# A change to a kernel

A Trainium2 kernel in raw Bass for eight cores. Each change is traced through the code before it is run; then its result is given, and at the end why.

## The inputs

From the reference program:

~~~python
D_MODEL = 1024
BATCH = 8
SEQ = 2048
DEPTH = 1
DEC_BATCH = 128
DEC_SEQ = 8
PAST_LEN = 16384
PAGE_SIZE = 128
D_CONV = D_MODEL
CONV_WIDTH = 3
POOL_WINDOWS = (2, 4, 8, 16)
N_POOL_GROUPS = len(POOL_WINDOWS)
D_POOL = D_MODEL
POOL_GROUP = D_POOL // N_POOL_GROUPS
POOL_BUF = max(POOL_WINDOWS) - 1
D_FF = 4 * D_MODEL
D_IN_ALL = 3 * D_CONV + D_POOL + 2 * D_MODEL
EPS = 1e-6
kernel_name = "gated_conv_pool_hybrid_step"
def setup_inputs(seed: int = 0) -> dict:
    key = jax.random.key(seed)
    ks = jax.random.split(key, 16)
    n = jax.random.normal
    f32 = jnp.float32
    return {
        "x_prompt": n(ks[0], (BATCH, SEQ, D_MODEL), f32),
        "x_sample": n(ks[1], (DEC_BATCH, DEC_SEQ, D_MODEL), f32),
        "state_conv": n(ks[2], (DEPTH, DEC_BATCH, CONV_WIDTH - 1, D_CONV), f32),
        "state_pool": n(ks[3], (DEPTH, DEC_BATCH, POOL_BUF, D_POOL), f32),
        "g_pre_mix": 1.0 + 0.05 * n(ks[4], (DEPTH, D_MODEL), f32),
        "w_in": n(ks[5], (DEPTH, D_MODEL, D_IN_ALL), f32) * D_MODEL ** -0.5,
        "b_gate": 0.1 * n(ks[6], (DEPTH, 2 * D_MODEL), f32),
        "w_conv": n(ks[7], (DEPTH, CONV_WIDTH, D_CONV), f32) * CONV_WIDTH ** -0.5,
        "w_out_conv": n(ks[8], (DEPTH, D_CONV, D_MODEL), f32) * D_CONV ** -0.5,
        "w_pool_group": n(ks[9], (DEPTH, N_POOL_GROUPS, POOL_GROUP, POOL_GROUP), f32) * POOL_GROUP ** -0.5,
        "pool_scale": 1.0 + 0.05 * n(ks[10], (DEPTH, D_POOL), f32),
        "w_o": n(ks[11], (DEPTH, D_MODEL, D_MODEL), f32) * D_MODEL ** -0.5,
        "g_post_mix": 1.0 + 0.05 * n(ks[12], (DEPTH, D_MODEL), f32),
        "g_pre_mlp": 1.0 + 0.05 * n(ks[13], (DEPTH, D_MODEL), f32),
        "w_up": n(ks[14], (DEPTH, D_MODEL, D_FF), f32) * D_MODEL ** -0.5,
        "w_down": n(ks[15], (DEPTH, D_FF, D_MODEL), f32) * D_FF ** -0.5,
        "g_post_mlp": 1.0 + 0.05 * n(jax.random.fold_in(key, 99), (DEPTH, D_MODEL), f32),
    }
~~~

## The kernel

This version passes the check below. Parts that the changes do not touch are left out, as marked.

~~~python
import numpy as np
from contextlib import ExitStack
import concourse.bass as bass
import concourse.mybir as mybir
from concourse.bass_utils import run_bass_kernel_spmd
F32 = mybir.dt.float32
BF16 = mybir.dt.bfloat16
ALU = mybir.AluOpType
AF = mybir.ActivationFunctionType
SZ = {F32: 4, BF16: 2}
D = 1024
KC = 8
EPS = 1e-6
NCORES = 8
POOL_W = (2, 4, 8, 16)
NP = 2048
NT = 17
TGS = [(0, 512, "p"), (512, 512, "p"), (1024, 512, "p"), (1536, 512, "p"), (2048, 128, "s")]
HTG = [(0, 1), (2, 3, 4)]
HBASE = [0, 1024]
XN_POOL = frozenset(range(1, 8))
NSTAT = 63
O_H = 0
O_A = 34816
O_PL = O_A + 18432
O_T = O_PL + 9216
O_SPT = O_T + 24832
O_M = O_SPT + 7680
O_S = O_M + 18432
AR_BYTES = 210112
NCH = 33
O_W = 138432
LOW = 8
O_WPG = O_W + NCH * 2048
SLOT = {}
for _j in range(8):
    for _c in range(3):
        SLOT[("a", 0, _j, _c)] = 8 + 3 * _j + _c
for _j, _s in enumerate((17, 20, 23, 26, 29, 16, 19, 22)):
# ... lines 40 to 45 left out
def half_of(tg):
    return 0 if tg < 2 else 1
def conv_no(j, tg):
    return 2 * j + tg if tg < 2 else 16 + 3 * j + (tg - 2)
def mix_no(m, tg):
    return 2 * m + tg if tg < 2 else 16 + 3 * m + (tg - 2)
def tile_group(i):
    return i // 4
def program_order():
    s = []
    def weights(*keys):
        for key in keys:
            s.append(("w", key))
    def sums_up(half, b):
        s.append(("ws", half, b))
    s.append(("setup",))
    for i in range(4):
        s.append(("xload", i))
    weights(*[("a", 0, 0, c) for c in range(3)], ("a", 0, 1, 0), ("a", 0, 1, 1))
    s.append(("warm", 22))
    s.append(("xnorm", 0))
    s.append(("xnorm", 1))
    weights(("a", 0, 1, 2), ("a", 0, 2, 0))
    s.append(("xtr", 0))
    s.append(("xnorm", 2))
    weights(("a", 0, 2, 1), ("a", 0, 2, 2))
    for i in range(4, 8):
        s.append(("xload", i))
    s.append(("xtr", 1))
    s.append(("xnorm", 3))
    s.append(("xtr", 2))
    s.append(("cbanks", ((0, 0),)))
    for lo, c in ((0, 0), (128, 0), (256, 0), (0, 1)):
        s.append(("cmm", 0, 0, lo, lo + 128, (c,)))
    s.append(("xtr", 3))
    s.append(("cmm", 0, 0, 128, 256, (1,)))
    s.append(("cmm", 0, 0, 256, 384, (1,)))
    for q in range(4):
        s.append(("cmm", 0, 0, 128 * q, 128 * q + 128, (2,) if q < 3 else (0, 1, 2)))
    s.append(("cew", 0, 0))
    s.append(("cbanks", ((1, 0),)))
    s.append(("cmm", 1, 0, 0, 512, (0, 1, 2)))
    s.append(("xnorm", 4))
    s.append(("cew", 1, 0))
    s.append(("xnorm", 5))
    weights(*[("a", 0, 3, c) for c in range(3)])
    for i in range(8, 11):
        s.append(("xload", i))
    s.append(("cbanks", ((2, 0),)))
    s.append(("cmm", 2, 0, 0, 512, (0, 1, 2)))
    s.append(("xtr", 4))
    s.append(("xtr", 5))
    s.append(("xnorm", 6))
    s.append(("cew", 2, 0))
    s.append(("xnorm", 7))
    weights(*[("a", 0, j, c) for j in range(4, 8) for c in range(3)])
    s.append(("wpg",))
    s.append(("cbanks", ((0, 1), (1, 1))))
    for q in range(4):
        for j in range(2):
            s.append(("cmm", j, 1, 128 * q, 128 * q + 128, (0, 1, 2)))
        if q < 2:
            s.append(("xtr", 6 + q))
    s.append(("cew", 0, 1))
    s.append(("cew", 1, 1))
    def conv(j, tg):
        s.append(("cbanks", ((j, tg),)))
        s.append(("cmm", j, tg, 0, TGS[tg][1], (0, 1, 2)))
        s.append(("cew", j, tg))
    weights(("u", 0, 0), ("m", 0, 0))
    conv(2, 1)
    ahead = {0: [("u", 0, 1)], 2: [("m", 0, 1)], 4: [("m", 0, 2), ("u", 0, 2)], 6: [("m", 0, 3)], 8: [("m", 0, 4)]}
    for n, (j, tg) in enumerate((j, tg) for j in range(3, 8) for tg in (0, 1)):
        weights(*ahead.get(n, ()))
        if n < 9:
            s.append(("xnorm", 8 + n))
            if 11 + n < NT:
                s.append(("xload", 11 + n))
        conv(j, tg)
        if n > 0:
            s.append(("xtr", 7 + n))
        if n == 1:
            s.append(("late_setup",))
    weights(("u", 0, 3))
    s.append(("b0_loads",))
    for i in range(3):
        s.append(("xr", i))
    for j in range(2):
        for tg in HTG[0]:
# ... lines 135 to 138 left out
        for tg in HTG[0]:
# ... lines 140 to 146 left out
        for tg in HTG[1]:
# ... lines 148 to 156 left out
        for tg in HTG[1]:
# ... lines 158 to 163 left out
        for tg in HTG[1]:
# ... lines 165 to 246 left out
        for key in ((1, 3), (3, 0), (3, 1), (3, 2), (3, 3)) if half == 1 else ():
# ... lines 248 to 264 left out
class Banks:
    def __init__(self):
        self.now = 0
        self.rest = [0] * 8
        self.held = set()
        self.freed = [()] * 8
        self.of = {}
        self.wait = {}
    def touch(self, b):
        self.now += 1
        self.rest[b] = self.now
    def take(self, key, after, hold=False):
        b = min((i for i in range(8) if i not in self.held), key=lambda i: self.rest[i])
        self.give(key, b, after)
        if hold:
            self.held.add(b)
    def take_pair(self, key, after):
        b = min(range(0, 8, 2), key=lambda i: max(self.rest[i], self.rest[i + 1]))
        self.give(key, b, after)
        self.give(key + (1,), b + 1, after)
    def give(self, key, b, after):
        self.touch(b)
        self.of[key], self.wait[key] = b, self.freed[b]
        self.freed[b] = after
    def end(self, *keys):
        for key in keys:
            self.held.discard(self.of[key])
            self.touch(self.of[key])
def plan_banks(order):
    B = Banks()
    for u in order:
        kind, a = u[0], u[1:]
        if kind == "warm":
            B.take(("warm",), ())
        elif kind == "xtr":
            B.take(("xtr", a[0]), (("evT", a[0]),))
            B.end(("xtr", a[0]))
        elif kind == "cbanks":
            for j, tg in a[0]:
                for c, end in enumerate(("xv", "z", "Ap")):
                    B.take(("conv", j, tg, c), ((end, conv_no(j, tg)),))
        elif kind == "cew":
            B.end(*[("conv", a[0], a[1], c) for c in (0, 1, 2)])
        elif kind == "u":
            B.take(("u",) + a, (("uc",) + a,))
            B.end(("u",) + a)
        elif kind == "m":
            for c, end in enumerate(("sig", "sig", "mA", "mB")):
                B.take(("m",) + a + (c,), ((end, mix_no(*a), c) if c < 2 else (end, mix_no(*a)),))
            B.end(*[("m",) + a + (c,) for c in range(4)])
        elif kind == "mixout":
            B.take_pair(("o", a[0]), (("mixn", a[0]),))
        elif kind == "first":
            B.end(("o", a[0]), ("o", a[0], 1))
        elif kind == "new":
            half, b, part = a
            for e in range(2):
                n = 2 * b + e
                if part == 1:
# ... lines 324 to 368 left out
def prod(xs):
    r = 1
    for x in xs:
        r *= int(x)
    return r
class Events:
    def __init__(self, nc, stack, known):
        self.nc, self.stack, self.known = nc, stack, known
        self.sems, self.count, self.value = {}, {}, {}
    def sem(self, name):
        if name not in self.sems:
            self.sems[name] = self.stack.enter_context(self.nc.semaphore(name))
        return self.sems[name]
    def up(self, name, by, event):
        self.count[name] = self.count.get(name, 0) + by
        self.value[event] = (name, self.count[name])
        return self.sem(name), by
    def tick(self, engine, *event):
        return self.up(engine + "_done", 1, event)
    def land(self, buffer, *event):
        return self.up("dma_" + buffer, 16, event)
    def at(self, *event):
        name, value = self.known[event] if self.known is not None else ("pe_done", 1)
        return self.sem(name), value
class Waiter:
    def __init__(self, eng):
        self.eng = eng
        self.seen = {}
    def wait_ge(self, sem, value):
        if self.seen.get(sem.name, 0) < value:
            self.seen[sem.name] = value
            self.eng.wait_ge(sem, value)
def view(t, boff, dt, shape):
    n = prod(shape)
    e0 = boff // 2
    ap = t[:, e0:e0 + n * SZ[dt] // 2]
    if dt != BF16:
        ap = ap.bitcast(dt)
    if len(shape) == 2:
        ap = ap.rearrange("p (a b) -> p a b", b=shape[1])
    elif len(shape) == 3:
        ap = ap.rearrange("p (a b c) -> p a b c", b=shape[1], c=shape[2])
    return ap
def write_program(nc, known):
    def din(name, shape):
        return nc.dram_tensor(name, list(shape), F32, kind="ExternalInput").ap()
    def dout(name, shape):
        return nc.dram_tensor(name, list(shape), F32, kind="ExternalOutput").ap()
# ... lines 417 to 438 left out
    x1_d = nc.dram_tensor("x1_d", [NT, 128, D], F32, kind="Internal").ap()
    def x_rows(i):
        return x_p[i * 128:(i + 1) * 128, :] if i < 16 else x_s[:, :]
    def y_rows(i):
        return y_p[i * 128:(i + 1) * 128, :] if i < 16 else y_s[:, :]
    def to_all(v):
        return bass.AP(v.tensor, 0, [[0, 128], [1, D]])
    stack = ExitStack()
    with stack:
        sb = lambda name, shape, dt: stack.enter_context(nc.sbuf_tensor(name, shape, dt))
        AR = sb("AR", [128, AR_BYTES // 2], BF16)
        IDB = sb("IDB", [128, 128], BF16)
        CS = sb("CS", [128, 72], F32)
        STAT = sb("STAT", [128, 64], F32)
        ZO = sb("ZO", [128, KC, 2], F32)
        UO = sb("UO", [128, KC, 15], F32)
        SCT = sb("SCT", [128, KC, 32], F32)
        FAC = sb("FAC", [128, 5, 16], F32)
        PS = stack.enter_context(nc.psum_tensor("PS", [128, 8, 512], F32))
        EV = Events(nc, stack, known)
        at, tick, land = EV.at, EV.tick, EV.land
        ORDER = program_order()
        BANK = plan_banks(ORDER)
        def arv(off, dt, shape):
            return view(AR, off, dt, shape)
        HH = [arv(O_H, BF16, [KC, 1024]), arv(O_H + 16384, BF16, [KC, 1152])]
        WPG = arv(O_WPG, BF16, [4, 2, 256])
        def hk(k, a, b):
            h = 0 if a < 1024 else 1
            return HH[h][:, k, a - HBASE[h]:b - HBASE[h]]
        def h_tile(i):
            h = 0 if i < 8 else 1
            l = i * 128 - HBASE[h]
            return HH[h][:, :, l:l + 128]
# ... lines 473 to 475 left out
        C_BG, C_WC, C_PS, C_GM, C_EPS = 0, 16, 40, 48, 64
        def cs(col, n=1):
            return CS[:, col:col + n]
        stat_col = {}
        def stat(*key):
            if key not in stat_col:
                stat_col[key] = len(stat_col) % NSTAT
            return STAT[:, stat_col[key]:stat_col[key] + 1]
# ... lines 484 to 499 left out
        def bank(*key):
            return PS[:, BANK.of[key], :]
        def pair(*key):
            return bass.AP(PS, BANK.of[key] * 512, [[4096, 128], [1, D]])
        XS = [arv(O_M + i * 4096, F32, [D]) for i in range(11)]
        Z = [arv(O_T + i * 4112, F32, [1028]) for i in range(2)]
        ZX = arv(O_SPT, F32, [1028])
        ZSX = [arv(O_T + 8224 + i * 640, F32, [16, 10]) for i in range(2)]
        XV = [arv(O_T + 9504 + i * 2048, F32, [512]) for i in range(2)]
        TCV = [arv(O_T + 13600 + i * 2048, F32, [512]) for i in range(2)]
        XN = [arv(O_T + 17696 + i * 2048, BF16, [D]) for i in range(3)]
        UC = [arv(O_T + i * 2112, F32, [527]) for i in range(3)]
        S1 = [arv(O_T + 6336 + i * 2048, F32, [512]) for i in range(2)]
        S2 = [arv(O_T + 10432 + i * 2048, F32, [512]) for i in range(2)]
        USX = [arv(O_T + 14528 + i * 1472, F32, [16, 23]) for i in range(2)]
        TMPC = arv(O_T + 17472, F32, [16])
        PB = arv(O_T + 17536, F32, [527])
        QB = arv(O_T + 19648, F32, [527])
        PSX = arv(O_T + 21760, F32, [16, 23])
        QSX = arv(O_T + 23232, F32, [16, 23])
        SPT = arv(O_SPT, F32, [KC, 240])
        IDF = arv(O_T + 9504, F32, [128])
        o = O_S + 5376
        GPM = arv(o + 16384, F32, [D])
        GPL = arv(o + 20480, F32, [D])
        XR = [[o + i * 4096 for i in range(3)],
              [143360, 147456, 76992, 81088, 85184, 55296, 38912, 47104, 63488]]
        MT = [[o + 12288, O_S], [68800, O_S]]
        HN = [[o + 24576 + i * 2048 for i in range(5)], [89280, 91328, 72896, 74944]]
        def xr(i):
            return arv(XR[0][i % 3] if i < 8 else XR[1][i - 8], F32, [D])
        def mt(i, dt):
            return arv(MT[i // 8 if i < 16 else 1][i % 2], dt, [D])
        def hn_slot(i):
            return i % 5 if i < 8 else i % 4
        def hn(i):
            return arv(HN[0 if i < 8 else 1][hn_slot(i)], BF16, [D])
        def conv_w(h, j, c):
            off = SLOT[("a", 0, j, c)] if h == 0 else SLOT[("a", 1, j)] + c
            return arv(O_W + off * 2048, BF16, [KC, 128])
        def w_chunk(key, c):
            return arv(O_W + (SLOT[key] + c) * 2048, BF16, [KC, 128])
        def w_out(nh):
            return arv(O_W + SLOT[("o", nh)] * 2048, BF16, [KC, 512])
        def w_rows(key):
            if key[0] == "a":
                return (w_a[key[2]][:, key[3]:key[3] + 1, :], 1) if key[1] == 0 else (w_a[key[2]], 3)
            if key[0] == "u":
                return w_u[key[2]], 2
            if key[0] == "m":
                return w_m[key[2]], 3
            return w_o[key[1]], 4
        W0, W1, W2, W3 = (144576 + i * 16384 for i in range(4))
        O_Y = 100352
        LAY = [
# ... lines 555 to 565 left out
        GPO = arv(0, F32, [D])
        XL = (4096, 8192, 12288, 43008, 47104, 75776, 79872, 38912,
              8192, 43008, 47104, 75776, 79872, 34816, 38912, 67584, 4096)
        SMT = arv(12288, F32, [D])
        SA = arv(133120, BF16, [32, 128])
        JUNK = arv(141312, BF16, [D])
        HF = [slice(0, 512), slice(512, 1024)]
        def act_at(u, q, n=1):
            return arv(O_A + (u // 8) * 32768 + q * 8192 + (u % 8) * 1024, BF16, [n * 512])
        def hq(half, q):
            return HH[half][:, 4 * (q // 2):4 * (q // 2) + 4, (q % 2) * 512:(q % 2) * 512 + 512]
        def ts_at(half, i):
            return arv(LAY[half]["ts"] + i * 4096, BF16, [4, 512])
        def up_raw(half, b, i):
            L = LAY[half]
            return arv(L["raw"][b % 3] + i * 2048 if i < 3 else L["a22"][b % 4], BF16, [8, 128])
        def up_sum(half, b, i):
            L = LAY[half]
            if i == 1:
                return up_raw(half, b, 2) if L["s1"] is None else arv(L["s1"][b % 2], BF16, [8, 128])
            return arv(L["ws"][b % 2][i - 2], BF16, [8, 128])
        def ubuf(half, kind, n):
            base, turns = {"p": (0, 2), "q": (2, 3), "c": (5, 2), "t": (7, 2)}[kind]
            return arv(LAY[half]["u"][base + n % turns], F32, [512])
        def bq(half, q, u, n=1):
            return arv(LAY[half]["b"][q] + u * 1024, BF16, [n * 512])
        def y_at(u, n=1):
            return arv(O_Y + u * 1024, BF16, [n * 512])
        def xl_at(i):
            return arv(XL[i], F32, [D])
        def t1v(half, i, side=None):
            off = LAY[half]["t1"][i]
            return arv(off, F32, [D]) if side is None else arv(off + side * 2048, F32, [512])
        def cr2v(half, i):
            return arv(LAY[half]["cr2"][i], F32, [512])
        def cl2v(half, i):
            return arv(LAY[half]["cl2"][i], F32, [512])
        def z_buffer(j, tg):
            return ZX if (half_of(tg), j) == (0, 2) else Z[j % 2]
        u_prompt = [u[1:] for u in ORDER if u[0] == "u" and TGS[u[2]][2] == "p"]
        u_place = {ju: n for n, ju in enumerate(u_prompt)}
        def uc_buffer(j, tg):
            return UC[u_place[j, tg] % 3]
        def tensor_program(e):
            w = Waiter(e)
            def bank_free(*key):
                for event in BANK.wait[key]:
                    w.wait_ge(*at(*event))
            def conv_products(j, tg, lo, hi, blocks):
                h, c0 = half_of(tg), TGS[tg][0]
                for i in range((c0 + lo) // 128, (c0 + hi + 127) // 128):
                    w.wait_ge(*at("evT", i))
                for c in blocks:
# ... lines 619 to 622 left out
                    for k in range(KC):
                        mm = e.matmul(bank("conv", j, tg, c)[:, lo:hi], wt[:, k, :], hk(k, c0 + lo, c0 + hi),
                                      start=(k == 0), stop=(k == KC - 1))
                    mm.then_inc(*tick("pe", "conv", conv_no(j, tg), c))
            def pool_product(j, tg):
                h, (c0, n, kind) = half_of(tg), TGS[tg]
                bank_free("u", j, tg)
                w.wait_ge(*at("w", ("u", h, j // 2)))
                wt = w_chunk(("u", h, j // 2), j % 2)
                for k in range(KC):
                    mm = e.matmul(bank("u", j, tg)[:, 0:n], wt[:, k, :], hk(k, c0, c0 + n),
                                  start=(k == 0), stop=(k == KC - 1))
                mm.then_inc(*tick("pe", "u", j, tg))
            def mix_products(m, tg):
# ... lines 637 to 646 left out
                bank_free("m", m, tg, 2)
                w.wait_ge(*at("Ap", conv_no(7, tg)))
                for k in range(KC):
                    mm = e.matmul(bank("m", m, tg, 2)[:, 0:n], w_chunk(("m", h, m), 0)[:, k, :],
# ... lines 651 to 659 left out
            def out_product(i):
                l = i * 128 - HBASE[0 if i < 8 else 1]
                w.wait_ge(*at("merge", mix_no(7, tile_group(i))))
                for nh in range(2):
                    bank_free(*(("o", i) + ((1,) if nh else ())))
                    w.wait_ge(*at("w", ("o", nh)))
                    for k in range(KC):
                        mm = e.matmul(PS[:, BANK.of["o", i] + nh, :], mgT[:, k, l:l + 128], w_out(nh)[:, k, :],
                                      start=(k == 0), stop=(k == KC - 1))
                    mm.then_inc(*tick("pe", "mix", i, nh))
            def up_product(b, wt, src, first):
                for k in range(4):
                    mm = e.matmul(PS[:, b, :], wt[:, k, :], src[:, k, :], start=(first and k == 0), stop=(k == 3),
                                  skip_group_check=True)
                return mm
# ... lines 675 to 721 left out
            def up_sample(b):
                bank_free("s", b)
                w.wait_ge(*at("up1", 1, b))
                w.wait_ge(*at("turned", 16))
                for fi in range(4):
                    f, second = fi // 2, fi % 2
                    for k in range(KC):
                        wt = up_raw(1, b, 2 * second + k // 4)
                        mm = e.matmul(bank("s", b)[:, fi * 128:(fi + 1) * 128], wt[:, 4 * f + k % 4, :],
                                      hk(k, 2048, 2176), start=(fi == 0 and k == 0), stop=(k == KC - 1),
                                      skip_group_check=True)
                mm.then_inc(*tick("pe", "Ms", b))
            def down(to, lhs, i, half, q, us, first, end):
                for n in us:
                    mm = e.matmul(PS[:, to, :], lhs(n)[:, i * 128:(i + 1) * 128], bq(half, q, n),
                                  start=(first and n == us[0]), stop=(end and n == us[-1]), skip_group_check=True)
                return mm
            def down_sample(to, odd, q, pc, first, end):
                for n in range(4 * pc, 4 * pc + 4):
                    mm = e.matmul(PS[:, to, :], SA[:, 2 * n + odd, :], bq(1, q, n), start=(first and n == 0),
                                  stop=(end and n == 15))
                return mm
            def acts(q):
                return lambda n: act_at(n, q)
# ... lines 746 to 821 left out
            def down_6(half):
                for pc in range(4):
                    w.wait_ge(*at("b0b", half, pc))
                    w.wait_ge(*at("a0", half, 1))
                    for i in range(4):
                        if pc == 0:
                            w.wait_ge(*at("P1", half, i))
                        mm = down(BANK.of["db", half, i], acts(0), i, half, 0, range(4 * pc, 4 * pc + 4), False, pc == 3)
                        if pc == 3:
                            mm.then_inc(*tick("pe", "D6", half, i))
            def down_7(half):
                w.wait_ge(*at("b1", half, 3))
                w.wait_ge(*at("a2", half, 1))
                for i in range(4):
                    w.wait_ge(*at("C12", half, i))
                    mm = down(BANK.of["db", half, i], acts(2), i, half, 1, range(16), False, True)
                    mm.then_inc(*tick("pe", "D7", half, i))
            def down_4(half):
                w.wait_ge(*at("b2", half, 3))
                w.wait_ge(*at("rq3", half, 15))
                for i in range(4):
                    w.wait_ge(*at("C22", half, i))
                    mm = down(BANK.of["db", half, i], acts(3), i, half, 2, range(16), False, True)
                    mm.then_inc(*tick("pe", "D4", half, i))
# ... lines 846 to 889 left out
        def scalar_program(e):
            w = Waiter(e)
            def square_sum(junk, x, ss, *event):
                e.activation(junk, x, AF.Square, accum_out=ss).then_inc(*tick("act", "sq", *event))
                w.wait_ge(*at("sq", *event))
                e.activation(ss, ss, AF.Sqrt, bias=cs(C_EPS), scale=1.0 / D).then_inc(*tick("act", "root", *event))
            def conv(j, tg):
                h, (c0, n, kind), no = half_of(tg), TGS[tg], conv_no(j, tg)
                l0 = c0 - HBASE[h]
                xv, tcv = XV[no % 2], TCV[no % 2]
                if kind == "p":
                    zb = z_buffer(j, tg)
                    taps, x_v, x_b, t_v = zb[:, l0:l0 + n], xv[:, 0:n], bank("conv", j, tg, 0)[:, 0:n], tcv[:, 0:n]
                    if tg == 2:
                        w.wait_ge(*at("cv2", conv_no(j - 2, 3) if j > 1 else conv_no(7, 1)))
                        e.activation(zb[:, 0:2], ZO[:, j, :], AF.Identity).then_inc(*tick("act", "z_edge", j, tg))
                else:
                    zb = ZSX[j % 2]
                    sw = lambda ap: ap[:, 0:n].rearrange("p (s t) -> p s t", t=8)
                    taps, x_v, x_b, t_v = zb[:, :, 0:8], sw(xv), sw(bank("conv", j, tg, 0)), sw(tcv)
                    if j == 0:
                        w.wait_ge(*at("stc"))
                    if j > 1:
                        w.wait_ge(*at("cv2", conv_no(j - 2, 4)))
                    e.activation(zb[:, :, 0:2], SCT[:, j, :].rearrange("p (s t) -> p s t", t=2),
                                 AF.Identity).then_inc(*tick("act", "z_edge", j, tg))
                if tg == 2 and j == 0:
                    w.wait_ge(*at("merge", mix_no(7, 1)))
                if no > 1:
                    w.wait_ge(*at("z", no - 2))
                w.wait_ge(*at("conv", no, 0))
                e.activation(x_v, x_b, AF.Identity).then_inc(*tick("act", "xv", no))
                w.wait_ge(*at("const"))
                if no > 1:
                    w.wait_ge(*at("Ap", no - 2))
                if tg in (2, 4):
                    w.wait_ge(*at("z_edge", j, tg))
                w.wait_ge(*at("z", no))
                e.activation(t_v, taps, AF.Identity, scale=cs(C_WC + j)).then_inc(*tick("act", "cv0", no))
                if kind == "s":
                    e.activation(SCT[:, j, :].rearrange("p (s t) -> p s t", t=2), zb[:, :, 8:10],
                                 AF.Identity).then_inc(*tick("act", "z_last", j, tg))
                elif tg in (1, 3):
                    e.activation(ZO[:, j, :], zb[:, 1024:1026], AF.Identity).then_inc(*tick("act", "z_last", j, tg))
            def pool(j, tg):
                n, kind = TGS[tg][1:]
                if kind == "p":
# ... lines 937 to 960 left out
            def gates(m, tg):
                n, q = TGS[tg][1], mix_no(m, tg)
                if q > 1:
                    w.wait_ge(*at("merge", q - 2))
                for b, s in ((0, S1), (1, S2)):
                    w.wait_ge(*at("gate", q, b))
                    e.activation(s[q % 2][:, 0:n], bank("m", m, tg, b)[:, 0:n], AF.Sigmoid,
                                 bias=cs(C_BG + 8 * b + m)).then_inc(*tick("act", "sig", q, b))
# ... lines 969 to 991 left out
            def up_c11(half, b):
                for f in range(2):
                    n = 2 * b + f
                    if n > 1:
                        w.wait_ge(*at("rq0", half, n - 2))
                    w.wait_ge(*at("M2", half, n))
                    e.activation(ubuf(half, "p", n), bank("a", half, n),
                                 AF.Relu).then_inc(*tick("act", "c11", half, n))
            def up_c21(half, b):
                for f in range(2):
                    n = 2 * b + f
                    if half == 1 and f == 0:
                        w.wait_ge(*at("sqs", b))
                    if n > 1:
                        w.wait_ge(*at("rq1", half, n - 2))
                    w.wait_ge(*at("M4", half, n))
                    e.activation(ubuf(half, "t", n), bank("b", half, n),
                                 AF.Relu).then_inc(*tick("act", "c21", half, n))
# ... lines 1010 to 1026 left out
            for u in ORDER:
# ... lines 1028 to 1104 left out
                elif kind == "d5":
                    half = a[0]
                    for i in range(4):
# ... lines 1108 to 1113 left out
                        e.activation(JUNK[:, HF[0]], cr2v(half, i), AF.Square,
                                     accum_out=stat("r", half, i)).then_inc(*tick("act", "sq_r", half, i))
                elif kind == "d6":
                    half = a[0]
# ... lines 1118 to 1129 left out
        def vector_program(e):
            w = Waiter(e)
            def reciprocal(ss, root, *event):
                w.wait_ge(*at(root, *event))
                e.reciprocal(ss, ss).then_inc(*tick("dve", "rstd", *event))
                w.wait_ge(*at("rstd", *event))
            def conv(j, tg):
                h, (c0, n, kind), no = half_of(tg), TGS[tg], conv_no(j, tg)
                l0 = c0 - HBASE[h]
                xv, tcv = XV[no % 2], TCV[no % 2]
                if kind == "p":
                    zb, nn = z_buffer(j, tg), n
                    z = lambda a, b: zb[:, l0 + a:l0 + b]
                    flat = lambda ap: ap[:, 0:n]
                    out = ApT[:, j, l0:l0 + n]
                    if j > 1 and (j, h) != (2, 0):
                        w.wait_ge(*at("z_last", j - 2, 1 if h == 0 else 3))
                        w.wait_ge(*at("cv0", conv_no(j - 2, 1 if h == 0 else 3)))
                    elif h == 1:
                        w.wait_ge(*at("z_last", 7, 1))
                else:
                    zb, nn = ZSX[j % 2], 8
                    z = lambda a, b: zb[:, :, a:b]
                    flat = lambda ap: ap[:, 0:n].rearrange("p (s t) -> p s t", t=8)
                    out = flat(ApT[:, j, l0:l0 + n])
                    if j > 1:
                        w.wait_ge(*at("z_last", j - 2, tg))
                w.wait_ge(*at("conv", no, 1))
                w.wait_ge(*at("xv", no))
                e.tensor_tensor(z(2, 2 + nn), flat(bank("conv", j, tg, 1)), flat(xv),
                                ALU.mult).then_inc(*tick("dve", "z", no))
                w.wait_ge(*at("const"))
                w.wait_ge(*at("z", no))
                w.wait_ge(*at("cv0", no))
                e.scalar_tensor_tensor(flat(tcv), z(1, 1 + nn), cs(C_WC + 8 + j), flat(tcv), ALU.mult,
                                       ALU.add).then_inc(*tick("dve", "cv1", no))
                w.wait_ge(*at("cv1", no))
                e.scalar_tensor_tensor(flat(tcv), z(2, 2 + nn), cs(C_WC + 16 + j), flat(tcv), ALU.mult,
                                       ALU.add).then_inc(*tick("dve", "cv2", no))
                w.wait_ge(*at("conv", no, 2))
                w.wait_ge(*at("cv2", no))
                e.tensor_tensor(out, flat(bank("conv", j, tg, 2)), flat(tcv),
                                ALU.mult).then_inc(*tick("dve", "Ap", no))
            def pool(j, tg):
                h, (c0, n, kind), g, pj = half_of(tg), TGS[tg], j // 2, j % 4
                l0, win = c0 - HBASE[h], POOL_W[j // 2]
# ... lines 1176 to 1219 left out
                if tg == 0:
# ... lines 1221 to 1223 left out
                    else:
                        nf = win - 1
                        w.wait_ge(*at("late"))
                        e.tensor_tensor(TMPC[:, 0:nf], total[:, 15:15 + nf], FAC[:, g, 0:nf],
                                        ALU.mult).then_inc(*tick("dve", "first_sums", j))
                        w.wait_ge(*at("first_sums", j))
                        e.scalar_tensor_tensor(plT[:, pj, 0:nf], uc[:, 15:15 + nf], -float(win), TMPC[:, 0:nf],
                                               ALU.mult, ALU.add).then_inc(*tick("dve", "pooled", j, tg))
            def merge(m, tg):
                h, (c0, n, kind), q = half_of(tg), TGS[tg], mix_no(m, tg)
# ... lines 1234 to 1236 left out
                w.wait_ge(*at("sig", q, 0))
                e.tensor_tensor(s1, bank("m", m, tg, 2)[:, 0:n], s1, ALU.mult).then_inc(*tick("dve", "mA", q))
                w.wait_ge(*at("late"))
                w.wait_ge(*at("Bp", q))
                w.wait_ge(*at("sig", q, 1))
                e.scalar_tensor_tensor(s2, bank("m", m, tg, 3)[:, 0:n], cs(C_PS + m), s2, ALU.mult,
                                       ALU.mult).then_inc(*tick("dve", "mB", q))
                w.wait_ge(*at("mB", q))
                e.tensor_tensor(mgT[:, m, l0:l0 + n], s1, s2, ALU.add).then_inc(*tick("dve", "merge", q))
# ... lines 1246 to 1285 left out
            def relu_square(x, n, half, q):
                e.scalar_tensor_tensor(act_at(n, q), x, 0.0, x, ALU.max, ALU.mult).then_inc(
                    *tick("dve", "rq" + str(q), half, n))
            def act_sum(name, half, out, a, b, op):
# ... lines 1290 to 1304 left out
            def acts(q):
                return lambda n, count: act_at(n, q, count)
            def down_sum(name, half, out, a, b, after, pc):
                for event in after:
                    w.wait_ge(*at(*event))
                e.tensor_tensor(bq(half, out, 4 * pc, 4), bq(half, a, 4 * pc, 4), bq(half, b, 4 * pc, 4),
                                ALU.subtract).then_inc(*tick("dve", name, half, pc))
            def sums_b0b(half):
                for pc in range(4):
                    down_sum("b0b", half, 0, 3, 0,
                             (("dn", half, 3, pc), ("D5", half, 3), ("b0", half, pc)), pc)
            def sums_b1(half):
                for pc in range(4):
                    after = (("dn", half, 3, pc),) if half == 0 else (("dn", 1, 3, pc), ("smp2", 3))
                    down_sum("b1", half, 1, 3, 1, after + (("b0", half, pc),), pc)
            def sums_b2(half):
                for pc in range(4):
                    down_sum("b2", half, 2, 2, 0, (("b0b", half, pc), ("D2", half, 3)), pc)
            def out_scale(x, t):
                ss = stat("y", t)
                reciprocal(ss, "root", "y", t)
                w.wait_ge(*at("gpo"))
                e.scalar_tensor_tensor(x, x, ss, GPO, ALU.mult, ALU.mult).then_inc(*tick("dve", "mlpn", t))
            for u in ORDER:
                kind, a = u[0], u[1:]
                if kind == "setup":
                    e.memset(cs(C_EPS), EPS).then_inc(*tick("dve", "eps"))
                    w.wait_ge(*at("ident"))
                    e.tensor_copy(IDB[:, :], IDF).then_inc(*tick("dve", "idb"))
                    for z in Z + [ZX]:
                        e.memset(z[:, 0:2], 0.0).then_inc(*tick("dve", "z_zero"))
                elif kind == "xnorm":
                    i = a[0]
                    ss = stat("x", i)
                    reciprocal(ss, "root", "x", i)
                    if i not in XN_POOL:
                        e.tensor_scalar(XN[i % 3], XS[i % 11], ss, None, ALU.mult).then_inc(*tick("dve", "xn", i))
                elif kind == "xtr":
                    i = a[0]
                    w.wait_ge(*at("tr", i))
                    w.wait_ge(*at("const"))
                    scale = bass.AP(CS, C_GM, [[72, 128], [1, KC], [0, 128]])
                    e.tensor_tensor(h_tile(i), bank("xtr", i).bitcast(BF16).rearrange("p (k t) -> p k t", t=128),
                                    scale, ALU.mult).then_inc(*tick("dve", "evT", i))
                elif kind == "cew":
                    conv(*a)
                elif kind == "late_setup":
                    w.wait_ge(*at("iota"))
                    for g, win in enumerate(POOL_W):
                        e.tensor_scalar(FAC[:, g, :], FAC[:, 4, :], float(win), None, ALU.min).then_inc(
                            *tick("dve", "late"))
                        w.wait_ge(*at("const"))
                        e.tensor_scalar(cs(C_PS + 2 * g, 2), cs(C_PS + 2 * g, 2), 1.0 / win, None, ALU.mult).then_inc(
                            *tick("dve", "fac_min", g))
                        w.wait_ge(*at("fac_min", g))
                        e.reciprocal(FAC[:, g, :], FAC[:, g, :]).then_inc(*tick("dve", "fac_rec", g))
                        w.wait_ge(*at("fac_rec", g))
                        e.tensor_scalar(FAC[:, g, :], FAC[:, g, :], float(win), None, ALU.mult).then_inc(
                            *tick("dve", "late"))
                elif kind == "u":
# ... lines 1365 to 1367 left out
                elif kind == "first":
# ... lines 1369 to 1371 left out
                    e.scalar_tensor_tensor(mt(i, F32), pair("o", i), stat("mix", i), GPM, ALU.mult,
                                           ALU.mult).then_inc(*tick("dve", "mixn", i))
                    if i > 7:
                        w.wait_ge(*at("xr", i))
                        w.wait_ge(*at("mixn", i))
                        e.tensor_tensor(xr(i), mt(i, F32), xr(i), ALU.add).then_inc(*tick("dve", "x1", i))
                elif kind == "second":
# ... lines 1379 to 1381 left out
                    e.scalar_tensor_tensor(hn(i), xr(i), stat("x1", i), GPL, ALU.mult,
                                           ALU.mult).then_inc(*tick("dve", "hn", i))
                elif kind == "hsum":
                    token_sums(*a)
                elif kind == "ws":
                    weight_sums(*a)
                elif kind == "fin" and a[2] == 2:
                    half, b, part = a
                    for n in (2 * b, 2 * b + 1):
# ... lines 1391 to 1398 left out
                        w.wait_ge(*at("c11", half, n))
                        e.tensor_tensor(act_at(n, 0), x, x, ALU.mult).then_inc(*tick("dve", "rq0", half, n))
                elif kind == "old" and a[2] in (6, 7):
                    half, b, part = a
# ... lines 1403 to 1462 left out
                elif kind == "d5":
                    half = a[0]
                    for i in range(4):
# ... lines 1466 to 1470 left out
                        w.wait_ge(*at("sq_r", half, i))
                        e.tensor_scalar(s0, s0, 1.0 / D, EPS, ALU.mult, ALU.add).then_inc(*tick("dve", "s0e", half, i))
                        w.wait_ge(*at("C22", half, i))
                        e.tensor_tensor(x, x, GPO[:, HF[1]], ALU.mult).then_inc(*tick("dve", "gp1", half, i))
                elif kind == "d6":
                    half = a[0]
                    for i in range(4):
                        t, s1 = 8 * half + 4 + i, stat("l", half, i)
                        w.wait_ge(*at("D4", half, i))
                        w.wait_ge(*at("sq_l", half, i))
                        e.tensor_tensor(cl2v(half, i), bank("db", half, i), GPO[:, HF[0]],
                                        ALU.mult).then_inc(*tick("dve", "gp0", half, i))
                        w.wait_ge(*at("root_l", half, i))
                        e.reciprocal(s1, s1).then_inc(*tick("dve", "rstd_l", half, i))
                        w.wait_ge(*at("rstd_l", half, i))
                        w.wait_ge(*at("xl", t))
                        for side, x in ((0, cl2v(half, i)), (1, cr2v(half, i))):
                            e.scalar_tensor_tensor(x, x, s1, xl_at(t)[:, HF[side]], ALU.mult,
                                                   ALU.add).then_inc(*tick("dve", "yl", t, side))
        def gpsimd_program(e):
            w = Waiter(e)
            def load_block(key):
                rows, n = w_rows(key)
                if key == ("a", 0, 0, 0):
                    w.wait_ge(*at("x", 0))
                elif key == ("a", 0, 3, 0):
                    w.wait_ge(*at("x", 5))
                elif key == ("u", 0, 0):
                    w.wait_ge(*at("conv", conv_no(0, 1), 2))
                elif key == ("m", 0, 0):
                    w.wait_ge(*at("conv", conv_no(1, 1), 1))
                elif key == ("u", 0, 1):
                    w.wait_ge(*at("conv", conv_no(2, 1), 0))
                elif key == ("m", 0, 1):
                    w.wait_ge(*at("conv", conv_no(3, 1), 0))
                elif key in (("m", 0, 2), ("u", 0, 2)):
                    w.wait_ge(*at("conv", conv_no(4, 1), 2))
                elif key in (("m", 0, 3), ("m", 0, 4)):
                    w.wait_ge(*at("conv", conv_no(5 if key[2] == 3 else 6, 1), 2))
                elif key == ("u", 0, 3):
                    w.wait_ge(*at("conv", conv_no(7, 1), 1))
                elif key == ("m", 0, 5):
                    w.wait_ge(*at("Bp", mix_no(0, 1)))
# ... lines 1514 to 1534 left out
                elif key == ("a", 1, 5):
                    w.wait_ge(*at("conv", conv_no(0, 4), 2))
                elif key in (("a", 1, 6), ("a", 1, 7)):
                    w.wait_ge(*at("conv", conv_no(key[2] - 5, 4), 2))
                elif key == ("u", 1, 0):
                    w.wait_ge(*at("conv", conv_no(3, 4), 2))
                elif key in (("m", 1, 0), ("u", 1, 1)):
                    w.wait_ge(*at("conv", conv_no(4, 4), 2))
                elif key in (("m", 1, 1), ("m", 1, 2)):
                    w.wait_ge(*at("conv", conv_no(4 + key[2], 4), 2))
                elif key == ("u", 1, 2):
                    w.wait_ge(*at("conv", conv_no(7, 4), 2))
                elif key == ("m", 1, 3):
                    w.wait_ge(*at("u", 1, 4))
# ... lines 1549 to 1619 left out
                    *land("dn%d_%d" % (q, pc), "dn", half, q, pc))
            def out_add(x, t):
                w.wait_ge(*at("xl", t))
                w.wait_ge(*at("mlpn", t))
                e.tensor_tensor(x, x, xl_at(t), ALU.add).then_inc(*tick("pool", "y", t))
            for u in ORDER:
                kind, a = u[0], u[1:]
                if kind == "setup":
                    e.memset(IDF, 0.0).then_inc(*tick("pool", "idf"))
                    w.wait_ge(*at("idf"))
                    e.affine_select(out=IDF, in_=IDF, compare_op=ALU.not_equal, fill=1.0, base=0,
                                    pattern=[[-1, 128]], channel_multiplier=1).then_inc(*tick("pool", "ident"))
                    e.iota(FAC[:, 4, :], pattern=[[1, 16]], base=1, channel_multiplier=0,
                           allow_small_or_imprecise_dtypes=True).then_inc(*tick("pool", "iota"))
                elif kind == "w":
                    load_block(a[0])
                elif kind == "wpg":
                    e.dma_start(out=WPG[:, :, :, :], in_=w_pg).then_inc(*land("wpg", "wpg"))
                elif kind == "xnorm" and a[0] in XN_POOL:
                    i = a[0]
                    w.wait_ge(*at("rstd", "x", i))
                    e.tensor_scalar(XN[i % 3], XS[i % 11], stat("x", i), None, ALU.mult).then_inc(
                        *tick("pool", "xn", i))
                elif kind == "first" and a[0] < 8:
                    i = a[0]
                    w.wait_ge(*at("xr", i))
                    w.wait_ge(*at("mixn", i))
                    e.tensor_tensor(xr(i), mt(i, F32), xr(i), ALU.add).then_inc(*tick("pool", "x1", i))
                elif kind == "upload":
                    load_up(*a)
                elif kind == "dnload":
                    load_down(*a)
                elif kind == "fin" and a[2] == 4:
                    half, b, part = a
                    for n in (2 * b, 2 * b + 1):
                        t = ubuf(half, "t", n)
                        if (half, n) == (0, 4):
                            w.wait_ge(*at("x1_out", 15))
                        elif (half, n) == (0, 9):
                            w.wait_ge(*at("x1_out", 10))
                        elif (half, n) == (0, 13):
                            w.wait_ge(*at("x1_out", 11))
                        w.wait_ge(*at("c21", half, n))
                        e.tensor_tensor(act_at(n, 1), t, t, ALU.mult).then_inc(*tick("pool", "rq1", half, n))
                elif kind == "upsmp":
                    b = a[0]
# ... lines 1666 to 1668 left out
                    w.wait_ge(*at("relu_s", b))
                    e.tensor_tensor(SA[:, 4 * b:4 * b + 4, :], t, t, ALU.mult).then_inc(*tick("pool", "sqs", b))
                elif kind == "d3" and a[0] == 1:
                    out_add(SMT, 16)
# ... lines 1673 to 1675 left out
        def sync_program(e):
            w = Waiter(e)
            def load_x1(*tiles):
                for t in tiles:
                    w.wait_ge(*at("x1_out", t))
# ... lines 1681 to 1695 left out
            def load_xr(i):
                if i < 3:
                    w.wait_ge(*at("xn", 16))
                elif i < 8:
                    w.wait_ge(*at("x1_out", i - 3))
# ... lines 1701 to 1715 left out
            for u in ORDER:
                kind, a = u[0], u[1:]
                if kind == "xload":
# ... lines 1719 to 1723 left out
                    elif i > 10:
                        w.wait_ge(*at("xn", i - 11))
                    e.dma_start(out=XS[i % 11], in_=x_rows(i)).then_inc(*land("x%d" % (i % 11), "x", i))
                elif kind == "late_setup":
                    e.dma_start(out=SCT[:, :, :], in_=st_conv).then_inc(*land("stc", "stc"))
                elif kind == "b0_loads":
                    w.wait_ge(*at("cv2", conv_no(2, 1)))
                    w.wait_ge(*at("z_last", 2, 1))
                    e.dma_start(out=SPT[:, :, :], in_=st_pool).then_inc(*land("stp", "stp"))
                    w.wait_ge(*at("xn", 10))
                    e.dma_start(out=GPM, in_=to_all(g_post_mix)).then_inc(*land("gpm", "gpm"))
                    e.dma_start(out=GPL, in_=to_all(g_pre_mlp)).then_inc(*land("gpl", "gpl"))
# ... lines 1736 to 1796 left out
def build_program():
    counts = write_program(bass.Bass("TRN2", target_bir_lowering=False), None)
    nc = bass.Bass("TRN2", target_bir_lowering=False)
    write_program(nc, counts)
    return nc
_NC_CACHE = {}
def kernel(**inputs):
# ... lines 1804 to 1842 left out
    R = res.results
# ... lines 1844 to 1852 left out
~~~

## The check

Each version is built for the chip and then run in the instruction-level simulator with its race detector on. The run must end, and the outputs must be finite and agree with the reference within bounds. A version can fail by a data race, a semaphore race, a deadlock, NaN or inf, wrong values, a read of memory that it has not written, or a refusal by the build. The simulator fills memory that was never written with NaN and refuses most reads of bytes that still belong to an earlier tile. The race detector takes semaphore waits and drains, with what follows from them, as order. Queue order serves between TensorE's matmuls and transposes, except in the row-tile case below; on another engine it does not order a compute instruction's write after an earlier compute instruction's read, whatever the distance. It also counts as data races, when nothing orders them, two engines on one PSUM bank and 32-partition quadrant, reads included; two matmuls from different row tiles of one tiling mode into one bank and quadrant; and two Pool instructions in which different Q7 cores both read or both write the same 16 partitions, the cores being counted from each operand's start partition. A wait on an engine's compute instruction covers its earlier compute instructions. Most reads of SBUF or PSUM bytes last written under another tensor's name are refused, padding included.

## Change 1, to the kernel above

~~~diff
--- before.py
+++ after.py
@@ -18,7 +18,6 @@
 TGS = [(0, 512, "p"), (512, 512, "p"), (1024, 512, "p"), (1536, 512, "p"), (2048, 128, "s")]
 HTG = [(0, 1), (2, 3, 4)]
 HBASE = [0, 1024]
-XN_POOL = frozenset(range(1, 8))
 NSTAT = 63
 O_H = 0
 O_A = 34816
@@ -61,57 +60,61 @@
     s.append(("setup",))
     for i in range(4):
         s.append(("xload", i))
-    weights(*[("a", 0, 0, c) for c in range(3)], ("a", 0, 1, 0), ("a", 0, 1, 1))
+    weights(*[("a", 0, j, c) for j in range(3) for c in range(3)])
     s.append(("warm", 22))
-    s.append(("xnorm", 0))
-    s.append(("xnorm", 1))
-    weights(("a", 0, 1, 2), ("a", 0, 2, 0))
-    s.append(("xtr", 0))
-    s.append(("xnorm", 2))
-    weights(("a", 0, 2, 1), ("a", 0, 2, 2))
     for i in range(4, 8):
         s.append(("xload", i))
+    def tiles(c, *which):
+        for q in which:
+            s.append(("cmm", 0, 0, 128 * q, 128 * q + 128, (c,)))
+    s.append(("xnorm", 0))
+    s.append(("xtr", 0))
+    s.append(("xnorm", 1))
     s.append(("xtr", 1))
+    s.append(("cbanks", ((0, 0),)))
+    tiles(0, 0)
+    s.append(("xnorm", 2))
+    s.append(("xtr", 2))
+    tiles(0, 1)
+    tiles(1, 0)
     s.append(("xnorm", 3))
-    s.append(("xtr", 2))
-    s.append(("cbanks", ((0, 0),)))
-    for lo, c in ((0, 0), (128, 0), (256, 0), (0, 1)):
-        s.append(("cmm", 0, 0, lo, lo + 128, (c,)))
     s.append(("xtr", 3))
-    s.append(("cmm", 0, 0, 128, 256, (1,)))
-    s.append(("cmm", 0, 0, 256, 384, (1,)))
-    for q in range(4):
-        s.append(("cmm", 0, 0, 128 * q, 128 * q + 128, (2,) if q < 3 else (0, 1, 2)))
+    tiles(0, 2)
+    tiles(1, 1, 2)
+    tiles(2, 0, 1, 2)
+    s.append(("cmm", 0, 0, 384, 512, (0, 1, 2)))
     s.append(("cew", 0, 0))
     s.append(("cbanks", ((1, 0),)))
     s.append(("cmm", 1, 0, 0, 512, (0, 1, 2)))
     s.append(("xnorm", 4))
     s.append(("cew", 1, 0))
-    s.append(("xnorm", 5))
     weights(*[("a", 0, 3, c) for c in range(3)])
     for i in range(8, 11):
         s.append(("xload", i))
-    s.append(("cbanks", ((2, 0),)))
-    s.append(("cmm", 2, 0, 0, 512, (0, 1, 2)))
+    s.append(("cbanks", ((2, 0), (0, 1))))
+    s.append(("cmm", 2, 0, 0, 512, (0,)))
     s.append(("xtr", 4))
+    s.append(("cmm", 0, 1, 0, 128, (0, 1, 2)))
+    s.append(("xnorm", 5))
+    s.append(("cmm", 2, 0, 0, 512, (1,)))
     s.append(("xtr", 5))
+    s.append(("cmm", 0, 1, 128, 256, (0, 1, 2)))
     s.append(("xnorm", 6))
+    s.append(("cmm", 2, 0, 0, 512, (2,)))
+    s.append(("xtr", 6))
     s.append(("cew", 2, 0))
-    s.append(("xnorm", 7))
+    s.append(("cmm", 0, 1, 256, 384, (0, 1, 2)))
     weights(*[("a", 0, j, c) for j in range(4, 8) for c in range(3)])
     s.append(("wpg",))
-    s.append(("cbanks", ((0, 1), (1, 1))))
-    for q in range(4):
-        for j in range(2):
-            s.append(("cmm", j, 1, 128 * q, 128 * q + 128, (0, 1, 2)))
-        if q < 2:
-            s.append(("xtr", 6 + q))
+    s.append(("xnorm", 7))
+    s.append(("xtr", 7))
+    s.append(("cmm", 0, 1, 384, 512, (0, 1, 2)))
     s.append(("cew", 0, 1))
-    s.append(("cew", 1, 1))
     def conv(j, tg):
         s.append(("cbanks", ((j, tg),)))
         s.append(("cmm", j, tg, 0, TGS[tg][1], (0, 1, 2)))
         s.append(("cew", j, tg))
+    conv(1, 1)
     weights(("u", 0, 0), ("m", 0, 0))
     conv(2, 1)
     ahead = {0: [("u", 0, 1)], 2: [("m", 0, 1)], 4: [("m", 0, 2), ("u", 0, 2)], 6: [("m", 0, 3)], 8: [("m", 0, 4)]}
@@ -1337,8 +1340,7 @@
                     i = a[0]
                     ss = stat("x", i)
                     reciprocal(ss, "root", "x", i)
-                    if i not in XN_POOL:
-                        e.tensor_scalar(XN[i % 3], XS[i % 11], ss, None, ALU.mult).then_inc(*tick("dve", "xn", i))
+                    e.tensor_scalar(XN[i % 3], XS[i % 11], ss, None, ALU.mult).then_inc(*tick("dve", "xn", i))
                 elif kind == "xtr":
                     i = a[0]
                     w.wait_ge(*at("tr", i))
@@ -1491,8 +1493,8 @@
             w = Waiter(e)
             def load_block(key):
                 rows, n = w_rows(key)
-                if key == ("a", 0, 0, 0):
-                    w.wait_ge(*at("x", 0))
+                if key in (("a", 0, 0, 1), ("a", 0, 0, 2)):
+                    w.wait_ge(*at("x", key[3] - 1))
                 elif key == ("a", 0, 3, 0):
                     w.wait_ge(*at("x", 5))
                 elif key == ("u", 0, 0):
@@ -1635,11 +1637,6 @@
                     load_block(a[0])
                 elif kind == "wpg":
                     e.dma_start(out=WPG[:, :, :, :], in_=w_pg).then_inc(*land("wpg", "wpg"))
-                elif kind == "xnorm" and a[0] in XN_POOL:
-                    i = a[0]
-                    w.wait_ge(*at("rstd", "x", i))
-                    e.tensor_scalar(XN[i % 3], XS[i % 11], stat("x", i), None, ALU.mult).then_inc(
-                        *tick("pool", "xn", i))
                 elif kind == "first" and a[0] < 8:
                     i = a[0]
                     w.wait_ge(*at("xr", i))
~~~

### Trace

1. The diff, in order.
 - `XN_POOL` is deleted. Its uses are in the vector and gpsimd `xnorm` branches.
 - `program_order` start: nine conv weight chunks are queued at once, and the x loads for tiles 4 to 7 come earlier. Each `xnorm` i is followed by `xtr` i, with conv (0,0) products cut per tile.
 - `program_order` second part: one `cbanks` takes (2,0) and (0,1) together, which is six PSUM banks. Transposes 4 to 7 are interleaved with those products, and (1,1) becomes an ordinary `conv(1, 1)`.
 - Vector `xnorm`: VectorE writes `XN[i % 3]` for every tile and ticks `xn` on `dve_done`.
 - `load_block`: the first chunk loses its wait. Chunks 1 and 2 wait for x 0 and x 1.
 - gpsimd: the `xnorm` branch goes, and with it a wait on `rstd`.

2. `XN_POOL`: the printed uses are the two branches, and both are edited. No printed use remains.

3. `XN` ring: does VectorE overwrite `XN[i % 3]` while the transpose of tile i-3 still reads it? The vector `xtr` branch has `w.wait_ge(*at("tr", i))`. In the new order `xtr` i-1 precedes `xnorm` i for tiles 1 to 7, so `xnorm` 3, writing slot 0, follows the wait on tr 0. `xnorm` 7, writing slot 1, follows tr 4. In the later loop `xnorm` 8 comes before `xtr` 8 but after `xtr` 5. Closed by that wait in VectorE program order.

4. New same-engine read: `tensor_scalar` reads `ss` right after the reciprocal writes it. The Trainium skill's VectorE page says consecutive Vector instructions without a semaphore may read a stale `[P,1]` scalar. `reciprocal` ends with `w.wait_ge(*at("rstd", *event))`, so the read is ordered. Operands are SBUF fp32 in and bf16 out, which is legal on VectorE.

5. Readers of `xn`: `xload` i above 10 waits for `("xn", i - 11)`, and `at` looks the event up by name, so it resolves to `dve_done`. That covers XS slot reuse: ScalarE's square of the slot precedes `root`, which precedes `rstd` and `xn`.

6. gpsimd waits that went: `rstd` x 1 to 7 used to hold back later gpsimd DMAs. The nine early chunks go to slots 8 to 16 for j 0 to 2, at 138432 + 8·2048 = 154816 and up. XS ends at 94976 + 11·4096 = 140032, so these do not overlap XS. The printed waits for `("a", 0, 3, 0)` and `("u", 0, 0)` stay. Part of `load_block` is left out, so nothing more is claimed there.

7. PSUM banks. `Banks.take` picks the unheld bank with the smallest `rest`. Nothing here passes `hold=True`, so an open conv bank is not protected except by having been touched recently. Running `plan_banks` over the new order:
 - warm: bank 0, rest 1.
 - xtr 0: bank 1, rest 3. xtr 1: bank 2, rest 5.
 - cbanks (0,0): banks 3, 4, 5 at rest 6, 7, 8.
 - xtr 2: bank 6, rest 10. xtr 3: bank 7, rest 12.
 - cew (0,0) ends banks 3, 4, 5 at 13, 14, 15.
 - cbanks (1,0): banks 0, 1, 2 at 16, 17, 18. Its cew leaves them at 19, 20, 21.
 - cbanks ((2,0),(0,1)): the smallest rests are 6 (10), 7 (12), 3 (13), 4 (14), 5 (15), 0 (19). So (2,0) gets 6, 7, 3 at 22, 23, 24, and (0,1) gets 4, 5, 0 at 25, 26, 27.
 - xtr 4: bank 1 (20), then 29. xtr 5: bank 2 (21), then 31.

8. xtr 6: the smallest rest is now bank 6 at 22, the xv bank of (2,0), whose `cew` has not yet come. Is that a deadlock? `give` stored `("xv", conv_no(2,0))` = xv 4 as the bank's free event. ScalarE issues xv 4 after `w.wait_ge(*at("z", no - 2))`, which is z 2, and `conv` 4,0. The block-0 products of (2,0) precede xtr 6 on TensorE, and z 2 lies in `cew` (1,0), earlier on VectorE. VectorE sits at evT 6 waiting for tr 6, but ScalarE does not need it for xv 4. So xv 4 can complete, then tr 6, then evT 6. This closes: bank 6 is already read out by then. Afterwards bank 6 stands at 33, and cew (2,0) touches 6, 7, 3 at 34, 35, 36.

9. xtr 7: the rests are bank 0 27, bank 1 29, bank 2 31, bank 3 36, bank 4 25, bank 5 26, bank 6 34, bank 7 35. The smallest is bank 4, the xv bank of (0,1). Its free event is `("xv", conv_no(0, 1))`, that is xv 1. What does xv 1 need? ScalarE's `conv` has `w.wait_ge(*at("conv", no, 0))` before the xv activation. `conv_products` ticks `("conv", 1, 0)` on each of the four `cmm` calls for (0,1), and `up` overwrites `self.value[event]`, so the value looked up is that of the fourth call.

10. The fourth call, `("cmm", 0, 1, 384, 512, (0, 1, 2))`, stands after `("xtr", 7)` in the order. Its `w.wait_ge(*at("evT", i))` also runs for i = (512 + 384)//128 = 7. The chain is therefore: TensorE at xtr 7 waits for xv 1; xv 1 waits for the fourth block-0 product; that product is behind xtr 7 in TensorE's program and also needs evT 7, which needs tr 7. This is a closed cycle.

11. Could something unseen break it? TensorE's `xtr` branch is left out, so its `bank_free("xtr", 7)` is not printed; the printed PSUM takers `pool_product`, `out_product` and `up_sample` call `bank_free` on their keys. Without the call, the transpose would write into bank 4 while three quarters of a partial product stand there, which is a fault of another kind.

12. The old order as a cross-check: there (2,0) took banks 3, 7, 4, and its `cew` came before `cbanks` of (0,1) and (1,1). Those took 0, 1, 2, 5, 6, 3, leaving 7 and 4 for xtr 6 and 7. No open bank was taken, which agrees with the passing state. Now xtr 4 and xtr 5 use up the two spare banks while six are open.

13. `load_block` start: chunk 0 goes at once to slot 8, and chunks 1 and 2 wait for x 0 and x 1. The loads of x 0 and x 1 sit on sync and depend on nothing here, so there is no cycle.

14. Weighing: the normalisation move and the weight waits close on printed lines. The bank plan gives xtr 7 the open xv bank of conv (0,1), so TensorE waits for a result that needs its own later matmul. The cycle comes from semaphore values and holds on every schedule. The earlier part shows no race. The run is expected to stop in a deadlock at transpose 7.

Verdict before the run: it deadlocks (chance of passing: 4 in 100).

### Result

The version deadlocked.

~~~text
DeadlockException: Deadlock detected!
simulate(): machine quiescent with 5 timeline(s) still parked — deadlock:
  Core 0: PE waits for ACT, ACT waits for PE.
  Core 0: PE is stuck at I-360 (EventSemaphore, just before kernel.py:862): act_done (Sem109) is 23 and must be >= 24. ACT I-5873 (Activation, kernel.py:924) would add 1, but comes 1 instruction after I-5872, where ACT is stuck; 650 more instructions would add to it.
  Core 0: ACT is stuck at I-5872 (EventSemaphore, just before kernel.py:924): pe_done (Sem101) is 34 and must be >= 36. PE I-369 (Matmult, kernel.py:862) would add 1, but comes 9 instructions after I-360, where PE is stuck; 664 more instructions would add to it.
  Core 0: SP is stuck at I-9863 (EventSemaphore, just before kernel.py:1729): dve_done (Sem100) is 40 and must be >= 52. DVE I-7394 (TensorTensor, kernel.py:1349) would add 1, but comes 1 instruction after I-7393, where DVE is stuck; 903 more instructions would add to it.
  Core 0: DVE is stuck at I-7393 (EventSemaphore, just before kernel.py:1349): pe_done (Sem101) is 34 and must be >= 35. PE I-369 (Matmult, kernel.py:862) would add 1, but comes 9 instructions after I-360, where PE is stuck; 664 more instructions would add to it.
  Core 0: PL is stuck at I-9531 (EventSemaphore, just before kernel.py:1562): pe_done (Sem101) is 34 and must be >= 38. PE I-369 (Matmult, kernel.py:862) would add 1, but comes 9 instructions after I-360, where PE is stuck; 664 more instructions would add to it.
~~~

## Trying a fix

Steps 7 to 10 found it: PE at 862 needs act_done 24, `xv` 1; ACT before 924 needs pe_done 36, the fourth block-0 product behind `xtr` 7. The `cbanks` of six open banks set it off; `plan_banks` must hold open conv banks.

~~~diff
--- before.py
+++ after.py
@@ -306,5 +306,5 @@
             for j, tg in a[0]:
                 for c, end in enumerate(("xv", "z", "Ap")):
-                    B.take(("conv", j, tg, c), ((end, conv_no(j, tg)),))
+                    B.take(("conv", j, tg, c), ((end, conv_no(j, tg)),), hold=True)
         elif kind == "cew":
             B.end(*[("conv", a[0], a[1], c) for c in (0, 1, 2)])
~~~

Banks 6, 7, 3, 4, 5 and 0 are now held, so transposes 4 to 7 take 1, 2, 1, 2 and wait only for `evT` 4 and 5, already ahead on VectorE. `B.end` in `cew` releases the holds. `conv(1, 1)` then gets 1, 6, 7. The remaining risks are the shifted rest order in later phases, `take_pair`, which ignores holds, and code first reached after transpose 7. These look smaller than the case for a pass. Chance of passing: 84 in 100.

The patched version passed the check.

The run confirms that the patched version ends without deadlock, race or wrong values; it was not run on a chip. The patch cures the fault and gives up no part of the change, only the planner's freedom to hand out an open bank. The forecast's "wait only for `evT` 4 and 5" fits transposes 6 and 7: transposes 4 and 5 wait for `z` 2 and `Ap` 2. `take_pair` still ignores `held`; no run showed a fault there.

## Why change 1 failed

A bank may be handed out again only if its release needs nothing that its new user holds back. That follows from in-order issue on TensorE and from `up`, which keeps the last value of an event. Before the change, recent touches alone kept open banks from the transposes; nothing held them.

The waits are the kernel's own semaphores, so a chip would hang too; the Trainium skill's page on hangs lists unsatisfiable waits as a cause.

The trace in hindsight. The verdict before the run was right. Steps 9 and 10 decided it, on the bank table of step 7, and they hold. Step 11 left open whether the unprinted transpose branch waits for its bank; PE's wait at I-360 settles that it does. Step 8's claim that transpose 6 gets through is confirmed by `pe_done` 34, which includes it: seven transposes, 12 + 3 + 3 products of the first three convs, and nine of (0,1). Step 6 made no claim about the left-out waits of `load_block`, and the results did not turn on them: the patched version passed with them as they were.

To carry over. When a reordering interleaves other bank users with products whose banks stay open, rerun the bank planner by hand. For each open bank that it hands out, check that the release waits for nothing that the new user holds back, such as a product later on the same TensorE queue. Bank 6 passed that test at transpose 6, and bank 4 failed it at transpose 7.
